# A change to a kernel

A Trainium2 kernel in Tile. Each change is traced through the code before it is run; then its result is given, and at the end why.

## The inputs

From the reference program:

~~~python
D_MODEL = 1024
BATCH = 1
SEQ = 1024
DEPTH = 1
PLE_DIM = 256
SB_HEADS = 8
SB_HEAD_DIM = 64
SB_WIDTH = SB_HEADS * SB_HEAD_DIM
SB_BLOCK = 128
ML_HEADS = 4
ML_HEAD_DIM = 128
ML_WIDTH = ML_HEADS * ML_HEAD_DIM
ML_CHUNK = 128
CONV_WIDTH = 4
PEER_HEADS = 8
PEER_KEYS = 128
PEER_EXPERTS = PEER_KEYS * PEER_KEYS
PEER_QDIM = 256
PEER_HALF = PEER_QDIM // 2
PEER_TOPK = 16
PEER_BLOCK = 128
ALPHA = (2.0 * DEPTH) ** 0.25
BETA = (8.0 * DEPTH) ** -0.25
LN_EPS = 1e-5
IN_SIZES = (SB_WIDTH, SB_WIDTH, SB_WIDTH, ML_WIDTH, ML_WIDTH, ML_WIDTH, ML_WIDTH, ML_HEADS, ML_HEADS, D_MODEL, D_MODEL)
IN_WIDTH = sum(IN_SIZES)
kernel_name = 'hybrid_stickbreak_mlstm_peer_deepnorm'
_first_inputs = setup_inputs
~~~

The reference program's inputs, by name, type and shape:

~~~text
x: float32 [1, 1024, 1024]
p: float32 [1, 1, 1024, 256]
ln0_g: float32 [1024]
ln0_b: float32 [1024]
w_in: float32 [1, 1024, 5640]
b_igate: float32 [1, 4]
b_fgate: float32 [1, 4]
conv_w: float32 [1, 4, 1024]
conv_b: float32 [1, 1024]
w_branch_sb: float32 [1, 512, 1024]
w_branch_ml: float32 [1, 512, 1024]
w_out: float32 [1, 1024, 1024]
ln1_g: float32 [1, 1024]
ln1_b: float32 [1, 1024]
peer_wq: float32 [1, 1024, 2048]
peer_k1: float32 [1, 128, 128]
peer_k2: float32 [1, 128, 128]
peer_u: float32 [1, 16384, 1024]
peer_v: float32 [1, 16384, 1024]
w_ple_gate: float32 [1, 1024, 1024]
w_ple: float32 [1, 256, 1024]
ln2_g: float32 [1, 1024]
ln2_b: float32 [1, 1024]
~~~

## The kernel

This version passes the check below. Parts that the changes do not touch are left out, as marked.

~~~python
import math
from contextlib import ExitStack
from itertools import chain
import concourse.bass as bass
import concourse.tile as tile
from concourse import mybir
from concourse._compat import with_exitstack
from concourse.masks import make_identity
F32 = mybir.dt.float32
F32R = mybir.dt.float32r
U32 = mybir.dt.uint32
U16 = mybir.dt.uint16
AF = mybir.ActivationFunctionType
OP = mybir.AluOpType
AX = mybir.AxisListType
D = 1024
S = 1024
P = 128
NTB = S // P
NH = 8
NM = 4
NE = 16384
ALPHA = 2.0 ** 0.25
LN_EPS = 1e-5
NEG = -(2.0 ** 100)
LOW = -3.0e38
ROW_US = 1.7
CD = 20
ED = 1
RANKS = [(0, 0, 1, 16), (16, 1, 2, 8), (24, 2, 3, 5), (29, 3, 4, 4), (33, 4, 5, 3), (36, 5, 8, 2), (42, 8, 16, 1)]
NC50 = 50
BLOCKS = [(0, 1), (2, 3, 4), (5, 6, 7)]
DENSE = (7, 3, 4)
OFF = (0, 256, 0)
DOFF = 256
SLOTS = 5
W = 384
TABLES = {AF.Exp: "natural_log_exp_and_others", AF.Ln: "natural_log_exp_and_others",
          AF.Sigmoid: "sigmoid_and_others", AF.Gelu: "gelu_and_others"}
class Merge:
    def __init__(self, *gens):
        self.live = [[0.0, i, g] for i, g in enumerate(gens)]
    def __iter__(self):
        now = 0.0
        while self.live:
            e = min(self.live, key=lambda x: x[:2])
            try:
                e[0] += next(e[2])
            except StopIteration:
                self.live.remove(e)
                continue
            t = min(x[0] for x in self.live)
            yield max(0.0, t - now)
            now = max(now, t)
class Stream:
    def __init__(self, load, ahead):
        self.items, self.load, self.ahead = [], load, ahead
        self.n, self.out = 0, []
    def get(self, ap):
        assert self.items[self.n] is ap
        while len(self.out) < len(self.items) and len(self.out) <= self.n + self.ahead:
            self.out.append(self.load(self.items[len(self.out)]))
        self.n += 1
        return self.out[self.n - 1]
@with_exitstack
def body(ctx: ExitStack, tc: tile.TileContext, a, out):
    nc = tc.nc
    sb = ctx.enter_context(tc.tile_pool(name="sb", bufs=1))
    ps = ctx.enter_context(tc.tile_pool(name="ps", bufs=1, space=bass.MemoryType.PSUM))
    dr = ctx.enter_context(tc.tile_pool(name="dr", bufs=1, space=bass.MemoryType.DRAM))
    vec, pe, pool, dma = nc.vector, nc.tensor, nc.gpsimd, nc.sync
    def order(after, before, kind=mybir.DependencyClass.NoSync):
        tc.add_manual_dep(after.ins, before.ins.name,
                          mybir.DependencyInfo(kind, mybir.DependencyReason.DATA), reason="order")
    class Chain:
        def __init__(self, depth):
            self.depth, self.past = depth, []
        def __getattr__(self, op):
            def f(*args, **kw):
                x = getattr(vec, op)(*args, **kw)
                self.past.append(x)
                if len(self.past) > self.depth:
                    order(x, self.past.pop(0), mybir.DependencyClass.Sync)
                return x
            return f
    class Act:
        table = load = None
        used = []
        switches = 0
        def activation(self, o, i, f, **kw):
            want = TABLES.get(f)
            if want and want != self.table:
                self.load, self.table = nc.scalar.preload_act_table_set(want), want
                self.switches += 1
                for x in self.used:
                    order(self.load, x)
                self.used = []
            x = nc.scalar.activation(o, i, f, **kw)
            if want:
                order(x, self.load)
                self.used.append(x)
        def loose(self, o, i, f):
            x = nc.scalar.activation(o, i, f)
            if self.table not in (None, TABLES[f]):
                order(nc.scalar.preload_act_table_set(self.table), x)
        def copy(self, o, i):
            nc.scalar.activation(o, i, AF.Copy)
    act = Act()
    def T(shape, dt, tag, bufs=1):
        return sb.tile(shape, dt, name=tag, tag=tag, bufs=bufs)
    def PT(tag, shape=(P, 512)):
        return ps.tile(list(shape), F32, name=tag, tag=tag, bufs={"g": 4, "z": 2, "m": 2}[tag])
    def big(name, shape):
        return sb.tile(list(shape), F32, name=name, tag="big", bufs=1)
    def c6(name, shape=(P, 4, W)):
        return sb.tile(list(shape), F32, name=name, tag="c6", bufs=2)
    def c4(name, shape=(P, D)):
        return sb.tile(list(shape), F32, name=name, tag="c4", bufs=7)
    def c2(name, shape=(P, 512)):
        return sb.tile(list(shape), F32, name=name, tag="c2", bufs=12)
# ... lines 121 to 128 left out
    tmp = c2("tmp")
    pool.affine_select(tmp[:, :P], zero[:, :P], pattern=[[-1, P]], compare_op=OP.is_gt, fill=NEG, base=0,
                       channel_multiplier=1)
    maskz = T([P, P], F32R, "maskz")
    vec.tensor_copy(maskz, tmp[:, :P])
    tmp = c2("tmp")
    pool.affine_select(tmp[:, :P], zero[:, :P], pattern=[[1, P]], compare_op=OP.is_ge, fill=NEG, base=0,
                       channel_multiplier=-1)
    maskm = T([P, P], F32R, "maskm")
# ... lines 138 to 140 left out
    iota50 = T([P, NC50], F32, "iota50")
    pool.iota(iota50, pattern=[[1, NC50]], base=0, channel_multiplier=0, allow_small_or_imprecise_dtypes=True)
    iota128 = T([P, P], F32, "iota128")
    pool.iota(iota128, pattern=[[1, P]], base=0, channel_multiplier=0, allow_small_or_imprecise_dtypes=True)
    convw = T([P, 8, 4], F32, "convw")
    dma.dma_start(convw, a["convw"])
    convb = T([P, 8], F32, "convb")
    dma.dma_start(convb, a["convb"])
    bif = T([64, 1], F32, "bif")
    dma.dma_start(bif[0:NM], a["b_i"])
    dma.dma_start(bif[32:32 + NM], a["b_f"])
    k12 = T([P, 2, P], F32, "k12")
    dma.dma_start(k12, a["k12"])
    def load_piece(ap):
        wf = T([P] + list(ap.shape[1:]), F32, "wf", 8)
        dma.dma_start(wf, ap)
        return wf
    stream = Stream(load_piece, 4)
    def resident(t, w=W):
        return lambda pc: t[:, 2 * pc:2 * pc + 2, :w]
    def gemm(unit, other, blocks, evac, wide, width):
        npc = len(unit)
        acc = [PT("g") for _ in blocks]
        for pc in range(npc):
            w = stream.get(unit[pc])
            o = other(pc)
            for n, b in enumerate(blocks):
                c = slice(b * P, (b + 1) * P)
                for kk in range(2):
                    first, last = pc == 0 and kk == 0, pc == npc - 1 and kk == 1
                    if wide:
                        pe.matmul(acc[n], o[:, kk, c], w[:, kk, :], start=first, stop=last)
                    else:
                        pe.matmul(acc[n][:, :width], w[:, kk, c], o[:, kk, :], start=first, stop=last)
            us = len(blocks) * 8 * (width * 0.4167 + 3) * 1e-3
            if pc < npc - 1:
                yield us
        for n in range(len(acc)):
            evac(n, acc[n])
        yield us
    def load_ln(i):
        r = []
        for n in "gb":
            src = a[f"ln{i}_{n}"]
            t = c4(f"ln{n}_")
            dma.dma_start(t, bass.AP(tensor=src.tensor, offset=src.offset, ap=[[0, P], [1, D]]))
            r.append(t)
        return r
    def layer_norm(xs, g, b):
        n = len(xs)
        st = T([P, 3, 2, 6], F32, "st", 2)
        mv = T([P, 3, 2], F32, "mv", 2)
        for i, xt in enumerate(xs):
            for c in range(2):
                vec.bn_stats(st[:, i, c, :], xt[:, c * 512:(c + 1) * 512])
            vec.bn_aggr(mv[:, i, :], st[:, i])
        r = T([P, 3, 3], F32, "rs", 2)
        ve, r0, r1 = (r[:, i, :n] for i in range(3))
        vec.tensor_scalar(ve, mv[:, :n, 1], LN_EPS, None, op0=OP.add)
        vec.tensor_scalar(r0.bitcast(U32), ve.bitcast(U32), 1, 0x7fffff00, op0=OP.logical_shift_right,
                          op1=OP.bitwise_xor)
        vec.tensor_scalar(r0, r0, 2.0 ** -65.5675, None, op0=OP.mult)
        for _ in range(3):
            vec.tensor_tensor(r1, r0, r0, op=OP.mult)
            vec.tensor_tensor(r1, r1, ve, op=OP.mult)
            vec.tensor_scalar(r1, r1, -0.5, 1.5, op0=OP.mult, op1=OP.add)
            vec.tensor_tensor(r0, r0, r1, op=OP.mult)
        for i, xt in enumerate(xs):
            vec.scalar_tensor_tensor(xt, xt, mv[:, i, 0:1], g, op0=OP.subtract, op1=OP.mult)
        for i, xt in enumerate(xs):
            vec.scalar_tensor_tensor(xt, xt, r[:, 1, i:i + 1], b, op0=OP.mult, op1=OP.add)
            yield i
    def transpose_to(xt, xT, b):
        for q in range(2):
            pt = PT("m")
            for k in range(4):
                pe.transpose(pt[:, k * P:(k + 1) * P], xt[:, (4 * q + k) * P:(4 * q + k + 1) * P], ident)
            c = (slice(None), slice(4 * q, 4 * q + 4), slice(b * P, (b + 1) * P))
            act.copy(xT[c], pt.rearrange("p (k t) -> p k t", k=4))
    h1Ts = T([P, 8, SLOTS * P], F32, "h1T")
    halo = T([P, 8, 3], F32, "halo")
    vec.memset(halo, 0.0)
    Cst = []
    for h in range(NM):
        t = T([P, 129], F32, f"C{h}")
        vec.memset(t, 0.0)
        Cst.append(t)
    mprev = T([NM, 1], F32, "mprev")
    vec.memset(mprev, 0.0)
    h0d = dr.tile([S, D], F32, name="h0d")
    h1d = dr.tile([S, D], F32, name="h1d")
    kTd = dr.tile([4, P, S], F32, name="kTd")
    vSd = dr.tile([4, P, NTB, P], F32, name="vSd")
    gated = [dr.tile([16, P, len(b) * P], F32, name=f"gated{i}") for i, b in enumerate(BLOCKS)]
    ogd = dr.tile([NTB, P, 512], F32, name="ogd")
    based = dr.tile([S, D], F32, name="based")
    ND = len(DENSE)
    Gd = dr.tile([ND, 8, 2, P, 64, 16], F32, name="Gd")
    def units(name):
        ap = a[name]
        return [[ap[u, pc] for pc in range(ap.shape[1])] for u in range(ap.shape[0])]
    plan = []
    def planned(name, order=None):
        us = units(name)
        r = []
        for u in (range(len(us)) if order is None else order):
            stream.items += us[u]
            r.append(us[u])
        return r
    for i, blk in enumerate(BLOCKS):
        q = {"main": planned("wmain", (3, 4, 6, 1, 2, 0, 5)), "gate": planned("wgate"), "sb": planned("wbsb"),
             "ml": planned("wbml"), "out": planned("wout"), "q": planned("wq"), "ple": []}
        for u in range(2):
            q["ple"].append((planned("wpg", (u,))[0], planned("wple", (u,))[0]))
        plan.append(q)
    experts = [(a["uE"][e], a["v"][e * P:(e + 1) * P, :]) for e in range(P)]
    stream.items += [x for e in experts for x in e]
    class Blk:
        pass
    blks = []
    for i, tbs in enumerate(BLOCKS):
        o = Blk()
        o.i, o.tbs, o.n, o.w, o.t0, o.q = i, tbs, len(tbs), len(tbs) * P, tbs[0] * P, plan[i]
        o.h1T = h1Ts[:, :, OFF[i]:OFF[i] + o.w]
        blks.append(o)
    def pre(o):
        g, b = load_ln(0)
        o.big = big("hcy", (P, 3, 8, W))
        o.hT, o.cqk, o.yT = (o.big[:, i] for i in range(3))
        for j in range(o.n):
            xt = c4("xt")
            r = slice(o.t0 + j * P, o.t0 + (j + 1) * P)
            dma.dma_start(xt, a["x"][r, :])
            for _ in layer_norm([xt], g, b):
                yield 4.0
            dma.dma_start(h0d[r, :], xt)
            transpose_to(xt, o.hT, j)
            yield 3.0
    def project(o):
        w, t0, hT = o.w, o.t0, o.hT
        rh = resident(hT, w)
        wiff = c2("wiff", (P, 8, 64))
        vec.memset(wiff[:, :, :36], 0.0)
        for c in range(2):
            dma.dma_start(wiff[:, :, 32 * c:32 * c + 4], a["wif"][:, :, 4 * c:4 * c + 4])
        pg = PT("m")
        for k in range(8):
            pe.matmul(pg[:36, :w], wiff[:, k, :36], hT[:, k, :w], start=k == 0, stop=k == 7)
        o.g = T([36, W], F32, "ifg", 1)[:, :w]
        F = slice(32, 32 + NM)
        fl = c2("fl")[:, :w]
        vec.tensor_scalar(o.g[0:NM], pg[0:NM, :w], bif[0:NM], None, op0=OP.add)
        vec.tensor_scalar(o.g[F], pg[F, :w], bif[F], None, op0=OP.add)
        act.activation(fl[F], o.g[F], AF.Abs)
        act.activation(fl[F], fl[F], AF.Exp, scale=-1.0)
        act.activation(fl[F], fl[F], AF.Ln, bias=1.0)
        vec.scalar_tensor_tensor(o.g[F], o.g[F], 0.0, fl[F], op0=OP.min, op1=OP.subtract)
        yield 24 * w * 0.42e-3
        o.qT = c6("qT")
        o.vx = T([P, 3, NM, 129], F32, "vx", 1)
        vec.memset(o.vx[:, :, :, 128:129], 1.0)
        def ev_conv(m, p_):
            raw = c2("raw")
            vec.tensor_copy(raw[:, 0:3], halo[:, m, :])
            act.activation(raw[:, 3:3 + w], p_[:, :w], AF.Copy)
            vec.tensor_copy(halo[:, m, :], raw[:, w:w + 3])
            y = c2("cy")[:, :w]
            act.activation(y, raw[:, 3:3 + w], AF.Identity, bias=convb[:, m:m + 1], scale=convw[:, m, 0:1])
            for j in range(1, 4):
                vec.scalar_tensor_tensor(y, raw[:, 3 - j:3 - j + w], convw[:, m, j:j + 1], y,
                                         op0=OP.mult, op1=OP.add)
            sg = c2("csg")[:, :w]
            act.activation(sg, y, AF.Sigmoid)
            vec.scalar_tensor_tensor(o.cqk[:, m, :w], y, 1.0 if m < 4 else 128.0 ** -0.5, sg,
                                     op0=OP.mult, op1=OP.mult)
        wm = o.q["main"]
        yield from gemm(wm[0], rh, range(4), ev_conv, False, w)
        yield from gemm(wm[1], rh, range(4), lambda m, p_: ev_conv(m + 4, p_), False, w)
        def stored(dst, n, func=AF.Copy):
            def f(m, p_):
                t = c2("stored")[:, :n]
                act.activation(t, p_[:, :n], func)
                d = dst(m)
                dma.dma_start(d, t if len(d.shape) == 2 else t.rearrange("p (a b) -> p a b", a=4))
            return f
        tb = o.tbs
        yield from gemm(wm[2], rh, range(o.n), stored(lambda n: ogd[tb[n]], 512, AF.Sigmoid), True, 512)
        yield from gemm(wm[3], rh, range(4), stored(lambda m: kTd[m, :, t0:t0 + w], w), False, w)
        yield from gemm(wm[4], rh, range(o.n), stored(
            lambda n: vSd[:, :, tb[n], :].rearrange("a p d -> p a d"), 512), True, 512)
        yield from gemm(wm[5], rh, range(4), lambda m, p_: act.activation(o.qT[:, m, :w], p_[:, :w], AF.Copy),
                        False, w)
        o.stored = stored
    def values(o):
        yield from gemm(o.q["main"][6], resident(o.hT, o.w), range(o.n), lambda n, p_: act.activation(
            o.vx[:, n, :, 0:128], p_.rearrange("p (h d) -> p h d", h=NM), AF.Copy), True, 512)
    def gates(o):
        rh = resident(o.hT, o.w)
        for i in range(4):
            yield from gemm(o.q["gate"][i], rh, range(4),
                            o.stored(lambda m, i=i: gated[o.i][i * 4 + m], o.w), False, o.w)
    def attention(o):
        o.os = c6("osT")
        kl = o.t0 + o.w
        work = []
        for pr in range(4):
            for j in range(o.n):
                for e in range(2):
                    nb = o.tbs[j] + 1
                    cs = [(4, nb - 4), (0, 4)] if nb > 4 else [(0, nb)]
                    row = {"pr": pr, "j": j, "e": e, "nb": nb, "carry": 0.0, "done": [], "n": len(cs)}
                    work += [(row, lo, n, i == 0) for i, (lo, n) in enumerate(cs)]
        kv = {}
        def load(pr):
            kt = c4("kt")
            dma.dma_start(kt[:, :kl], kTd[pr, :, :kl])
            vt = c4("vt", (P, NTB, P))
            dma.dma_start(vt[:, :kl // P, :], vSd[pr, :, :kl // P, :])
            kv[pr] = kt, vt
        load(0)
        live = {}
        def s1(k):
            row, lo, n, first = work[k]
            pr, w = row["pr"], n * P
            if pr + 1 not in kv and pr < 3:
                load(pr + 1)
            rows = slice(row["e"] * 64, row["e"] * 64 + 64)
            tsl = slice(row["j"] * P, (row["j"] + 1) * P)
            pz = PT("z")
            pe.matmul(pz[:, :w], o.qT[rows, pr, tsl], kv[pr][0][rows, lo * P:lo * P + w], start=True, stop=True)
            if first:
                pe.matmul(pz[:, w - P:w], identr, maskz, start=False, stop=True, skip_group_check=True)
            sp = c2("asp")[:, :w]
            act.activation(sp, pz[:, :w], AF.Abs, scale=0.125)
# ... lines 375 to 379 left out
        def s2(k):
            row = work[k][0]
            pz, sp, rt = live[k]
            vec.tensor_tensor_scan(sp[:, ::-1], sp[:, ::-1], rt[:, ::-1], row["carry"], OP.add, OP.add)
            row["carry"] = sp[:, 0:1]
            vec.scalar_tensor_tensor(rt, pz, 0.125, sp, op0=OP.mult, op1=OP.subtract)
            act.activation(rt, rt, AF.Exp)
        def s3(k):
            row, lo, n, first = work[k]
            rt = live.pop(k)[2]
            pw = PT("m")
            for s in range(n):
                pe.transpose(pw[:, s * P:(s + 1) * P], rt[:, s * P:(s + 1) * P], ident)
            wT = c2("awT")
            act.copy(wT[:, :n * P], pw[:, :n * P])
            row["done"].append((lo, n, wT))
# ... lines 396 to 409 left out
        N = len(work)
# ... lines 411 to 420 left out
    def mlstm(o):
        li, lf, cqk, vx = o.g[0:NM], o.g[32:32 + NM], o.cqk, o.vx
        for j in range(o.n):
# ... lines 424 to 426 left out
            R = c2("mR", (P, 4, P))
            bcum, M, nM = (R[0:NM, i, :] for i in (1, 2, 3))
            R = R[0:68, 0, :]
            vec.memset(R, 0.0)
            G = R[0:NM, :]
# ... lines 432 to 463 left out
            E = c2("mE", (P, NM, P))
# ... lines 465 to 476 left out
            for hp in range(2):
# ... lines 478 to 492 left out
                for e in range(2):
                    h = 2 * hp + e
                    pe.matmul(pC[:, e, :], kn[:, h, :], vx[:, j, h, :], start=True, stop=True)
                for e in range(2):
                    h = 2 * hp + e
# ... lines 498 to 500 left out
            dn = T([P, NM], F32, "mdn", 2)
            act.activation(dn, nd[:, :, 128], AF.Abs)
            vec.tensor_tensor(dn, dn, ae[:, 1, :], op=OP.max)
            vec.reciprocal(dn, dn)
# ... lines 505 to 510 left out
            for h in range(NM):
                pe.transpose(po[:, h * P:(h + 1) * P], om[:, h, :], ident)
            act.activation(cqk[:, 0:4, tsl], po.rearrange("p (k t) -> p k t", k=4), AF.Copy)
            yield 2.0
    def branch(o):
        w = o.w
        yT = o.yT
        for br, src in enumerate((o.os, o.cqk)):
            for u in range(2):
                def ev(m, p_):
                    gt = c2("gtl")[:, :w]
                    dma.dma_start(gt, gated[o.i][8 * br + u * 4 + m])
                    act.activation(gt, gt, AF.Sigmoid)
                    yt = yT[:, u * 4 + m, :w]
                    if br == 0:
                        vec.tensor_tensor(yt, p_[:, :w], gt, op=OP.mult)
                    else:
                        vec.tensor_tensor(gt, p_[:, :w], gt, op=OP.mult)
                        vec.tensor_tensor(yt, yt, gt, op=OP.add)
                yield from gemm(o.q["sb" if br == 0 else "ml"][u], resident(src, w),
                                range(4), ev, False, w)
        mx = [c4("mx") for _ in range(o.n)]
        for j in range(o.n):
            dma.dma_start(mx[j], h0d[o.t0 + j * P:o.t0 + (j + 1) * P, :])
        g, b = load_ln(1)
        wo = [[stream.get(p) for p in o.q["out"][u]] for u in range(2)]
        for n in range(o.n):
            for u in range(2):
                acc = PT("g")
                for k in range(8):
                    pe.matmul(acc, yT[:, k, n * P:(n + 1) * P], wo[u][k // 2][:, k % 2, :],
                              start=k == 0, stop=k == 7)
                c = slice(u * 512, (u + 1) * 512)
                vec.scalar_tensor_tensor(mx[n][:, c], mx[n][:, c], ALPHA, acc, op0=OP.mult, op1=OP.add)
                yield 7.0
            for _ in layer_norm([mx[n]], g, b):
                dma.dma_start(h1d[o.t0 + n * P:o.t0 + (n + 1) * P, :], mx[n])
                transpose_to(mx[n], o.h1T, n)
                yield 1.0
    def keys(o):
        w = o.w
        r1 = resident(o.h1T, w)
        o.VI = [(T([P, 2, NH, 16], F32, "V", 3), T([P, 2, NH, 16], U16, "I", 3)) for _ in range(o.n)]
        def ev_q(u):
            def f(m, p_):
                hh = u * 4 + m
                head, half = hh // 2, hh % 2
                q = c2("pq")[:, :w]
                act.activation(q, p_[:, :w], AF.Copy)
                psc = PT("m")
                for j in range(o.n):
                    pe.matmul(psc[:, j * P:(j + 1) * P], q[:, j * P:(j + 1) * P], k12[:, half, :],
                              start=True, stop=True)
                sc = c2("sc", (P, 4, P))
                act.activation(sc[:, :o.n], psc[:, :w].rearrange("p (j n) -> p j n", j=o.n), AF.Copy)
                for j in range(o.n):
                    V, I = o.VI[j]
                    v, i = V[:, half, head, :], I[:, half, head, :]
                    vec.max(v[:, 0:8], sc[:, j, :])
                    vec.max_index(i[:, 0:8], v[:, 0:8], sc[:, j, :])
                    vec.match_replace(sc[:, j, :], v[:, 0:8], sc[:, j, :], LOW)
                    vec.max(v[:, 8:16], sc[:, j, :])
                    vec.max_index(i[:, 8:16], v[:, 8:16], sc[:, j, :])
            return f
        for u in range(4):
            yield from gemm(o.q["q"][u], r1, range(4), ev_q(u), False, w)
    def embed(o):
        r1 = resident(o.h1T, o.w)
        pTf = c4("pTf", (P, 2, 512))[:, :, :o.w]
        dma.dma_start(pTf, a["pT"][:, :, o.t0:o.t0 + o.w])
        for u in range(2):
            c = slice(u * 512, (u + 1) * 512)
            gs = [c2("gs") for _ in range(o.n)]
            yield from gemm(o.q["ple"][u][0], r1, range(o.n),
                            lambda n, p_: act.activation(gs[n], p_, AF.Sigmoid), True, 512)
            def ev_p(n, p_):
                r = slice(o.t0 + n * P, o.t0 + (n + 1) * P)
                h = c2("h1p")
                dma.dma_start(h, h1d[r, c])
                vec.tensor_tensor(gs[n], gs[n], p_, op=OP.mult)
                vec.scalar_tensor_tensor(h, h, ALPHA, gs[n], op0=OP.mult, op1=OP.add)
                dma.dma_start(based[r, c], h)
            yield from gemm(o.q["ple"][u][1], lambda pc: pTf, range(o.n), ev_p, True, 512)
    chosen = {}
    cvec, evec = Chain(CD), Chain(ED)
    def choose(o, tbs):
        for tb in tbs:
            j = tb - o.tbs[0]
            V, I = o.VI[j]
            t4 = c2("top", (P, 4, P))
            fI = t4[:, 0:2, :].rearrange("p a (h k) -> p a h k", h=NH)
            ts = t4[:, 2, :].rearrange("p (h k) -> p h k", h=NH)
# ... lines 603 to 607 left out
            for of, a0, a1, nb in RANKS:
                na = a1 - a0
                for dst, src in ((cv, V), (ci, fI)):
                    d = dst[:, :, of:of + na * nb]
                    if na == 1:
                        cvec.tensor_tensor(d, src[:, 0, :, a0:a1].to_broadcast([P, NH, nb]), src[:, 1, :, 0:nb],
                                          op=OP.add)
                    elif nb == 1:
                        cvec.tensor_tensor(d, src[:, 0, :, a0:a1], src[:, 1, :, 0:1].to_broadcast([P, NH, na]),
                                          op=OP.add)
                    else:
                        cvec.tensor_tensor(d.rearrange("p h (a b) -> p h a b", b=nb),
                                          src[:, 0, :, a0:a1, None].to_broadcast([P, NH, na, nb]),
                                          src[:, 1, :, None, 0:nb].to_broadcast([P, NH, na, nb]), op=OP.add)
            yield 2.0
            pos = T([P, NH, 16], U32, "pos", 1)
# ... lines 624 to 634 left out
            for h in range(NH):
                eq = c4("eq", (P, 16, NC50))
                cvec.tensor_tensor(eq, iota50[:, None, :].to_broadcast([P, 16, NC50]),
                                  fp[:, h, :, None].to_broadcast([P, 16, NC50]), op=OP.is_equal)
                cvec.tensor_tensor(eq, eq, ci[:, h, None, :].to_broadcast([P, 16, NC50]), op=OP.mult)
                cvec.tensor_reduce(idf[:, h, :], eq, axis=AX.X, op=OP.add)
                yield 2.6
            vidx = T([P, P], U32, "vidx", 5)
            cvec.tensor_copy(vidx, idf.rearrange("p h k -> p (h k)"))
            gt = T([P, NH, 16], F32, "gt", 5)
            cvec.tensor_tensor(gt, ts, ts[:, :, 0:1].to_broadcast([P, NH, 16]), op=OP.subtract)
            act.loose(gt, gt, AF.Exp)
            sm = T([P, NH], F32, "sm", 1)
            cvec.tensor_reduce(sm, gt, axis=AX.X, op=OP.add)
            cvec.reciprocal(sm, sm)
            cvec.tensor_tensor(gt, gt, sm[:, :, None].to_broadcast([P, NH, 16]), op=OP.mult)
            if tb in DENSE:
                yield from spread(DENSE.index(tb), vidx, gt)
            else:
                chosen[tb] = vidx, gt
                ex.add(tb)
                yield 1.0
    def spread(d, vidx, gt):
        sel = T([P, 3, P], F32, "sel", 1)
        f = c2("self", (P, 2, P))
        ii = c2("seli", (P, 2, P)).bitcast(U32)
        vec.tensor_scalar(ii[:, 0], vidx, 7, None, op0=OP.logical_shift_right)
        vec.tensor_scalar(ii[:, 1], vidx, 127, None, op0=OP.bitwise_and)
        vec.tensor_copy(f, ii)
        pt = PT("m", (P, 4, P))
        pe.transpose(pt[:, 0], f[:, 0], ident)
        pe.transpose(pt[:, 1], f[:, 1], ident)
        pe.transpose(pt[:, 2], gt.rearrange("p h k -> p (h k)"), ident)
        act.copy(sel, pt[:, 0:3])
        yield 2.0
        for q in range(8):
            st = [c4("stage", (P, 64, 16)) for _ in range(2)]
            for t in range(q * 16, q * 16 + 16, 4):
                A, B = (c2(n, (P, 4, P)) for n in ("ohA", "ohB"))
                pg = PT("z", (P, 4, P))
                for k in range(4):
                    c = slice(t + k, t + k + 1)
                    vec.tensor_scalar(A[:, k], iota128, sel[:, 0, c], sel[:, 2, c], op0=OP.is_equal, op1=OP.mult)
                    pool.tensor_scalar(B[:, k], iota128, sel[:, 1, c], None, op0=OP.is_equal)
                    pe.matmul(pg[:, k], B[:, k], A[:, k], start=True, stop=True)
                for i in range(2):
                    act.copy(st[i][:, :, t % 16:t % 16 + 4],
                             pg[:, :, i * 64:(i + 1) * 64].rearrange("p k i -> p i k"))
                yield 2.0
            for i in range(2):
                dma.dma_start(Gd[d, q, i], st[i])
    def dense():
        w = ND * P
        acc = [[PT("g"), PT("g")], [PT("g"), PT("g")], [PT("z"), PT("z")]]
        gp = big("gp", (P, 3, 8 * ND, 8, 16))
        todo = []
        def back(e, y, wv):
            for d in range(ND):
                for c in range(2):
                    pe.matmul(acc[d][c], y[:, d * P:(d + 1) * P], wv[:, c * 512:(c + 1) * 512],
                              start=e == 0, stop=e == P - 1)
        for e in range(P):
            r = e // 8 % 3
            if e % 8 == 0:
                i, k = divmod(e, 64)
                dma.dma_start(gp[:, r], Gd[:, :, i, :, k:k + 8, :].rearrange("d q p i t -> p (d q) i t"))
            wu = stream.get(experts[e][0])
            wv = stream.get(experts[e][1])
            pu = PT("m")
            for k in range(8):
                pe.matmul(pu[:, :w], wu[:, k, :], h1Ts[:, k, DOFF:DOFF + w], start=k == 0, stop=k == 7)
            y = c2("y")[:, :w]
            act.activation(y, pu[:, :w], AF.Gelu)
            y3 = y.rearrange("p (a t) -> p a t", t=16)
            vec.tensor_tensor(y3, y3, gp[:, r, :, e % 8, :], op=OP.mult)
            todo.append((e, y, wv))
            if len(todo) > 1:
                back(*todo.pop(0))
            yield 10.4
        back(*todo.pop(0))
        g, b = load_ln(2)
        hs = []
        for d, tb in enumerate(DENSE):
            h = c4("accd")
            dma.dma_start(h, based[tb * P:(tb + 1) * P, :])
            for c in range(2):
                cs = slice(c * 512, (c + 1) * 512)
                vec.tensor_tensor(h[:, cs], h[:, cs], acc[d][c], op=OP.add)
            hs.append(h)
        for d in layer_norm(hs, g, b):
            dma.dma_start(out[DENSE[d] * P:(DENSE[d] + 1) * P, :], hs[d])
            yield 1.0
    K = 6
    class Experts:
        def __init__(self):
            self.todo, self.ready, self.gens = [], [], []
            self.e = self.v = None
            self.fifo = []
        def add(self, tb):
            self.todo.append(tb)
        def row(self, idx, s, use):
            vr = T([P, D], F32, "vr", K)
            pool.indirect_dma_start(out=vr, out_offset=None, in_=use[0],
                                    in_offset=bass.IndirectOffsetOnAxis(ap=idx[:, s:s + 1], axis=0))
            self.fifo.append((vr, use[1]))
            while len(self.fifo) >= K:
                self.pop()
        def pop(self):
            vr, f = self.fifo.pop(0)
            f(vr)
        def flush(self):
            while self.fifo:
                self.pop()
        def first(self, tb):
            vidx, gt = chosen[tb]
            w = T([P, P], F32, "w", 2)
            h = c4("h1r")
            dma.dma_start(h, h1d[tb * P:(tb + 1) * P, :])
            for s in range(P):
                self.row(vidx, s, (a["u"], lambda vr, s=s: evec.scalar_tensor_tensor(
                    vr, vr, 1.0, h, op0=OP.mult, op1=OP.mult, accum_out=w[:, s:s + 1])))
                yield ROW_US
            self.flush()
            self.ready.append((tb, w, vidx, gt))
        def second(self, tb, w, vidx, gt):
            act.loose(w, w, AF.Gelu)
            vec.tensor_tensor(w, w, gt.rearrange("p h k -> p (h k)"), op=OP.mult)
            acc = c4("acc")
            dma.dma_start(acc, based[tb * P:(tb + 1) * P, :])
# ... lines 764 to 787 left out
    ex = Experts()
    def main():
        yield from pre(blks[0])
        for i, o in enumerate(blks):
# ... lines 792 to 815 left out
def _pieces(w):
    k, n = w.shape
    return w.reshape(k // 256, 2, P, n // 512, 512).transpose(3, 0, 2, 1, 4)
# ... lines 819 to 846 left out
def _np_stack(parts):
    import numpy as np
    return np.stack(parts, axis=1)
def kernel(**inputs):
# ... lines 851 to 855 left out
    for name, v in layout({k: np.asarray(v) for k, v in inputs.items()}).items():
        v = np.ascontiguousarray(v)
        arrays[f"in_{name}_dram"] = v
        aps[name] = nc.dram_tensor(f"in_{name}_dram", v.shape, mybir.dt.from_np(v.dtype), kind="ExternalInput").ap()
    out = nc.dram_tensor("out_0_dram", (S, D), F32, kind="ExternalOutput").ap()
# ... lines 861 to 865 left out
~~~

## The check

Each version is built for the chip and then run in the instruction-level simulator with its race detector on. The run must end, and the outputs must be finite and agree with the reference within bounds. A version can fail by a data race, a semaphore race, a deadlock, NaN or inf, wrong values, a read of memory that it has not written, or a refusal by the build. The simulator fills memory that was never written with NaN and refuses most reads of bytes that still belong to an earlier tile. Tile gives a tile its slot at its first write; tiles of one tag take their slots in the order in which the code first writes them, while other ready work may be reordered; a deadlock over slots is found when the kernel is built.

## Change 1, to the kernel above

~~~diff
--- before.py
+++ after.py
@@ -27,11 +27,14 @@
 ROW_US = 1.7
 CD = 20
 ED = 1
+K = 6
 RANKS = [(0, 0, 1, 16), (16, 1, 2, 8), (24, 2, 3, 5), (29, 3, 4, 4), (33, 4, 5, 3), (36, 5, 8, 2), (42, 8, 16, 1)]
 NC50 = 50
 BLOCKS = [(0, 1), (2, 3, 4), (5, 6, 7)]
 DENSE = (7, 3, 4)
 OFF = (0, 256, 0)
+FAST = {0}
+FASTQ = {0}
 DOFF = 256
 SLOTS = 5
 W = 384
@@ -53,13 +56,16 @@
             yield max(0.0, t - now)
             now = max(now, t)
 class Stream:
-    def __init__(self, load, ahead):
-        self.items, self.load, self.ahead = [], load, ahead
-        self.n, self.out = 0, []
+    def __init__(self, load, split, ahead):
+        self.items, self.load, self.split, self.ahead = [], load, split, ahead
+        self.n, self.raw, self.out = 0, [], []
     def get(self, ap):
-        assert self.items[self.n] is ap
-        while len(self.out) < len(self.items) and len(self.out) <= self.n + self.ahead:
-            self.out.append(self.load(self.items[len(self.out)]))
+        assert self.items[self.n][0] is ap
+        while len(self.out) < len(self.items) and len(self.out) <= self.n + 1:
+            while len(self.raw) < len(self.items) and len(self.raw) <= self.n + self.ahead:
+                self.raw.append(self.load(self.items[len(self.raw)][0]))
+            i = len(self.out)
+            self.out.append(self.split(self.raw[i]) if self.items[i][1] else [self.raw[i]])
         self.n += 1
         return self.out[self.n - 1]
 @with_exitstack
@@ -151,13 +157,40 @@
     dma.dma_start(bif[32:32 + NM], a["b_f"])
     k12 = T([P, 2, P], F32, "k12")
     dma.dma_start(k12, a["k12"])
+    def split(src, hi, lo):
+        act.activation(hi, src, AF.Copy)
+        vec.tensor_tensor(lo, src, hi, op=OP.subtract)
     def load_piece(ap):
         wf = T([P] + list(ap.shape[1:]), F32, "wf", 8)
         dma.dma_start(wf, ap)
         return wf
-    stream = Stream(load_piece, 4)
-    def resident(t, w=W):
-        return lambda pc: t[:, 2 * pc:2 * pc + 2, :w]
+    def split_piece(wf):
+        hl = [T([P, 2, 512], F32R, "wf", 8) for _ in range(2)]
+        split(wf, *hl)
+        return hl
+    stream = Stream(load_piece, split_piece, 4)
+    def mm(o, l, r, first, last):
+        if len(l) == 1:
+            pe.matmul(o, l[0], r[0], start=first, stop=last)
+        else:
+            pe.matmul(o, l[0], r[0], start=first, stop=False)
+            pe.matmul(o, l[0], r[1], start=False, stop=False)
+            pe.matmul(o, l[1], r[0], start=False, stop=last)
+    class Plain:
+        def __init__(self, t):
+            self.t = t
+        def put(self, q, c, src):
+            act.copy(self.t[:, 4 * q:4 * q + 4, c], src)
+        def __call__(self, pc):
+            return [self.t[:, 2 * pc:2 * pc + 2, :]]
+    class Halves:
+        def __init__(self):
+            self.hl = [[T([P, 4, 2 * P], F32R, "vr", K) for _ in range(2)] for _ in range(2)]
+        def put(self, q, c, src):
+            split(src, self.hl[0][q][:, :, c], self.hl[1][q][:, :, c])
+        def __call__(self, pc):
+            i = pc % 2 * 2
+            return [t[pc // 2][:, i:i + 2, :] for t in self.hl]
     def gemm(unit, other, blocks, evac, wide, width):
         npc = len(unit)
         acc = [PT("g") for _ in blocks]
@@ -169,9 +202,9 @@
                 for kk in range(2):
                     first, last = pc == 0 and kk == 0, pc == npc - 1 and kk == 1
                     if wide:
-                        pe.matmul(acc[n], o[:, kk, c], w[:, kk, :], start=first, stop=last)
+                        mm(acc[n], [t[:, kk, c] for t in o], [t[:, kk, :] for t in w], first, last)
                     else:
-                        pe.matmul(acc[n][:, :width], w[:, kk, c], o[:, kk, :], start=first, stop=last)
+                        mm(acc[n][:, :width], [t[:, kk, c] for t in w], [t[:, kk, :] for t in o], first, last)
             us = len(blocks) * 8 * (width * 0.4167 + 3) * 1e-3
             if pc < npc - 1:
                 yield us
@@ -215,8 +248,7 @@
             pt = PT("m")
             for k in range(4):
                 pe.transpose(pt[:, k * P:(k + 1) * P], xt[:, (4 * q + k) * P:(4 * q + k + 1) * P], ident)
-            c = (slice(None), slice(4 * q, 4 * q + 4), slice(b * P, (b + 1) * P))
-            act.copy(xT[c], pt.rearrange("p (k t) -> p k t", k=4))
+            xT.put(q, slice(b * P, (b + 1) * P), pt.rearrange("p (k t) -> p k t", k=4))
     h1Ts = T([P, 8, SLOTS * P], F32, "h1T")
     halo = T([P, 8, 3], F32, "halo")
     vec.memset(halo, 0.0)
@@ -240,21 +272,21 @@
         ap = a[name]
         return [[ap[u, pc] for pc in range(ap.shape[1])] for u in range(ap.shape[0])]
     plan = []
-    def planned(name, order=None):
+    def planned(name, order=None, fast=False):
         us = units(name)
         r = []
         for u in (range(len(us)) if order is None else order):
-            stream.items += us[u]
+            stream.items += [(p, fast) for p in us[u]]
             r.append(us[u])
         return r
     for i, blk in enumerate(BLOCKS):
-        q = {"main": planned("wmain", (3, 4, 6, 1, 2, 0, 5)), "gate": planned("wgate"), "sb": planned("wbsb"),
-             "ml": planned("wbml"), "out": planned("wout"), "q": planned("wq"), "ple": []}
+        q = {"main": planned("wmain", (3, 4, 6, 1, 2, 0, 5), i in FAST), "gate": planned("wgate", None, i in FAST), "sb": planned("wbsb"),
+             "ml": planned("wbml"), "out": planned("wout"), "q": planned("wq", None, i in FASTQ), "ple": []}
         for u in range(2):
-            q["ple"].append((planned("wpg", (u,))[0], planned("wple", (u,))[0]))
+            q["ple"].append((planned("wpg", (u,), i in FASTQ)[0], planned("wple", (u,))[0]))
         plan.append(q)
     experts = [(a["uE"][e], a["v"][e * P:(e + 1) * P, :]) for e in range(P)]
-    stream.items += [x for e in experts for x in e]
+    stream.items += [(x, False) for e in experts for x in e]
     class Blk:
         pass
     blks = []
@@ -262,11 +294,13 @@
         o = Blk()
         o.i, o.tbs, o.n, o.w, o.t0, o.q = i, tbs, len(tbs), len(tbs) * P, tbs[0] * P, plan[i]
         o.h1T = h1Ts[:, :, OFF[i]:OFF[i] + o.w]
+        o.h1 = Plain(o.h1T)
         blks.append(o)
     def pre(o):
         g, b = load_ln(0)
         o.big = big("hcy", (P, 3, 8, W))
-        o.hT, o.cqk, o.yT = (o.big[:, i] for i in range(3))
+        o.hT, o.cqk, o.yT = (o.big[:, i, :, :o.w] for i in range(3))
+        o.hT = Halves() if o.i in FAST else Plain(o.hT)
         for j in range(o.n):
             xt = c4("xt")
             r = slice(o.t0 + j * P, o.t0 + (j + 1) * P)
@@ -278,14 +312,18 @@
             yield 3.0
     def project(o):
         w, t0, hT = o.w, o.t0, o.hT
-        rh = resident(hT, w)
+        rh = hT
         wiff = c2("wiff", (P, 8, 64))
         vec.memset(wiff[:, :, :36], 0.0)
         for c in range(2):
             dma.dma_start(wiff[:, :, 32 * c:32 * c + 4], a["wif"][:, :, 4 * c:4 * c + 4])
+        wif = [wiff]
+        if o.i in FAST:
+            wif = [T([P, 8, 64], F32R, "c2", 12) for _ in range(2)]
+            split(wiff[:, :, :36], *[t[:, :, :36] for t in wif])
         pg = PT("m")
         for k in range(8):
-            pe.matmul(pg[:36, :w], wiff[:, k, :36], hT[:, k, :w], start=k == 0, stop=k == 7)
+            mm(pg[:36, :w], [t[:, k, :36] for t in wif], [t[:, k % 2, :] for t in hT(k // 2)], k == 0, k == 7)
         o.g = T([36, W], F32, "ifg", 1)[:, :w]
         F = slice(32, 32 + NM)
         fl = c2("fl")[:, :w]
@@ -332,10 +370,10 @@
                         False, w)
         o.stored = stored
     def values(o):
-        yield from gemm(o.q["main"][6], resident(o.hT, o.w), range(o.n), lambda n, p_: act.activation(
+        yield from gemm(o.q["main"][6], o.hT, range(o.n), lambda n, p_: act.activation(
             o.vx[:, n, :, 0:128], p_.rearrange("p (h d) -> p h d", h=NM), AF.Copy), True, 512)
     def gates(o):
-        rh = resident(o.hT, o.w)
+        rh = o.hT
         for i in range(4):
             yield from gemm(o.q["gate"][i], rh, range(4),
                             o.stored(lambda m, i=i: gated[o.i][i * 4 + m], o.w), False, o.w)
@@ -527,13 +565,15 @@
                     else:
                         vec.tensor_tensor(gt, p_[:, :w], gt, op=OP.mult)
                         vec.tensor_tensor(yt, yt, gt, op=OP.add)
-                yield from gemm(o.q["sb" if br == 0 else "ml"][u], resident(src, w),
+                yield from gemm(o.q["sb" if br == 0 else "ml"][u], Plain(src),
                                 range(4), ev, False, w)
         mx = [c4("mx") for _ in range(o.n)]
         for j in range(o.n):
             dma.dma_start(mx[j], h0d[o.t0 + j * P:o.t0 + (j + 1) * P, :])
         g, b = load_ln(1)
-        wo = [[stream.get(p) for p in o.q["out"][u]] for u in range(2)]
+        if o.i in FASTQ:
+            o.h1 = Halves()
+        wo = [[stream.get(p)[0] for p in o.q["out"][u]] for u in range(2)]
         for n in range(o.n):
             for u in range(2):
                 acc = PT("g")
@@ -545,11 +585,11 @@
                 yield 7.0
             for _ in layer_norm([mx[n]], g, b):
                 dma.dma_start(h1d[o.t0 + n * P:o.t0 + (n + 1) * P, :], mx[n])
-                transpose_to(mx[n], o.h1T, n)
+                transpose_to(mx[n], o.h1, n)
                 yield 1.0
     def keys(o):
         w = o.w
-        r1 = resident(o.h1T, w)
+        r1 = o.h1
         o.VI = [(T([P, 2, NH, 16], F32, "V", 3), T([P, 2, NH, 16], U16, "I", 3)) for _ in range(o.n)]
         def ev_q(u):
             def f(m, p_):
@@ -575,7 +615,7 @@
         for u in range(4):
             yield from gemm(o.q["q"][u], r1, range(4), ev_q(u), False, w)
     def embed(o):
-        r1 = resident(o.h1T, o.w)
+        r1 = o.h1
         pTf = c4("pTf", (P, 2, 512))[:, :, :o.w]
         dma.dma_start(pTf, a["pT"][:, :, o.t0:o.t0 + o.w])
         for u in range(2):
@@ -590,7 +630,7 @@
                 vec.tensor_tensor(gs[n], gs[n], p_, op=OP.mult)
                 vec.scalar_tensor_tensor(h, h, ALPHA, gs[n], op0=OP.mult, op1=OP.add)
                 dma.dma_start(based[r, c], h)
-            yield from gemm(o.q["ple"][u][1], lambda pc: pTf, range(o.n), ev_p, True, 512)
+            yield from gemm(o.q["ple"][u][1], lambda pc: [pTf], range(o.n), ev_p, True, 512)
     chosen = {}
     cvec, evec = Chain(CD), Chain(ED)
     def choose(o, tbs):
@@ -649,18 +689,20 @@
             cvec.reciprocal(sm, sm)
             cvec.tensor_tensor(gt, gt, sm[:, :, None].to_broadcast([P, NH, 16]), op=OP.mult)
             if tb in DENSE:
-                yield from spread(DENSE.index(tb), vidx, gt)
+                yield from spread(tb, vidx, gt)
             else:
                 chosen[tb] = vidx, gt
                 ex.add(tb)
                 yield 1.0
-    def spread(d, vidx, gt):
+    def spread(tb, vidx, gt):
+        d = DENSE.index(tb)
         sel = T([P, 3, P], F32, "sel", 1)
         f = c2("self", (P, 2, P))
         ii = c2("seli", (P, 2, P)).bitcast(U32)
         vec.tensor_scalar(ii[:, 0], vidx, 7, None, op0=OP.logical_shift_right)
         vec.tensor_scalar(ii[:, 1], vidx, 127, None, op0=OP.bitwise_and)
         vec.tensor_copy(f, ii)
+        last = tb in BLOCKS[-1]
         pt = PT("m", (P, 4, P))
         pe.transpose(pt[:, 0], f[:, 0], ident)
         pe.transpose(pt[:, 1], f[:, 1], ident)
@@ -675,7 +717,13 @@
                 for k in range(4):
                     c = slice(t + k, t + k + 1)
                     vec.tensor_scalar(A[:, k], iota128, sel[:, 0, c], sel[:, 2, c], op0=OP.is_equal, op1=OP.mult)
-                    pool.tensor_scalar(B[:, k], iota128, sel[:, 1, c], None, op0=OP.is_equal)
+                    if last and k > 1:
+                        act.activation(B[:, k], iota128, AF.Abs, bias=sel[:, 1, c], scale=-1.0)
+                    else:
+                        pool.tensor_scalar(B[:, k], iota128, sel[:, 1, c], None, op0=OP.is_equal)
+                if last:
+                    act.activation(B[:, 2:4], B[:, 2:4], AF.Relu, bias=1.0, scale=-1.0)
+                for k in range(4):
                     pe.matmul(pg[:, k], B[:, k], A[:, k], start=True, stop=True)
                 for i in range(2):
                     act.copy(st[i][:, :, t % 16:t % 16 + 4],
@@ -698,8 +746,8 @@
             if e % 8 == 0:
                 i, k = divmod(e, 64)
                 dma.dma_start(gp[:, r], Gd[:, :, i, :, k:k + 8, :].rearrange("d q p i t -> p (d q) i t"))
-            wu = stream.get(experts[e][0])
-            wv = stream.get(experts[e][1])
+            wu = stream.get(experts[e][0])[0]
+            wv = stream.get(experts[e][1])[0]
             pu = PT("m")
             for k in range(8):
                 pe.matmul(pu[:, :w], wu[:, k, :], h1Ts[:, k, DOFF:DOFF + w], start=k == 0, stop=k == 7)
@@ -724,7 +772,6 @@
         for d in layer_norm(hs, g, b):
             dma.dma_start(out[DENSE[d] * P:(DENSE[d] + 1) * P, :], hs[d])
             yield 1.0
-    K = 6
     class Experts:
         def __init__(self):
             self.todo, self.ready, self.gens = [], [], []
~~~

### Trace

1. The diff, hunk by hunk.
 - Constants: `K = 6` moves to module level; `FAST = {0}` and `FASTQ = {0}` are new.
 - `Stream`: keeps `raw` and `out` lists; items become (ap, fast) pairs; results become lists of one or two tiles.
 - Helpers: `split`, `split_piece` (F32R, tag "wf", 8 slots), `mm`, `Plain`, and `Halves` (four F32R tiles, tag "vr"). `resident` is removed.
 - `gemm`: calls `mm` over lists.
 - `transpose_to`: calls `xT.put`.
 - `planned` and `plan`: carry fast flags.
 - `pre`: slices `o.big` to `:o.w`, and `hT` becomes `Halves` or `Plain`.
 - `project`: `wif` may be split into two "c2" tiles.
 - `values`, `gates`, `branch`, `keys`, `embed`: use the new objects; `branch` passes `Plain(src)`.
 - `spread`: in the last block, one-hot columns 2 and 3 are made by ScalarE.
 - `dense`: takes `[0]` of each stream result.

2. Stream slots, tag "wf", 8 slots of 4096 B. The first `get(0)` loads r0 to r4 (5 slots), then split 0 takes 2, making 7. Split 1 takes the eighth, and r0's slot once split 0 has read it. At `get(n)` in steady state the live tiles are r(n+1)..r(n+4), s(n) and s(n+1), so 4+2+2 = 8. Tiles s(n-1) are freed by matmuls that `gemm` traces before the next `get`. The count closes exactly.

3. Does `wo` in `branch` deadlock? It holds 8 plain pieces. At its last `get`, q0 to q3 raws and the q0 split are also requested, but their first writes come after all eight `wo` loads in code order. They wait for slots that the out matmuls free, and those matmuls need none of the q tiles. `Copy` is not in `TABLES`, so the waiting split adds no table-order edge. No cycle is visible.

4. Tag "vr", 6 slots. The tile `[P, 4, 256]` is 4096 B, the same as `[P, D]`. `Halves` for hT takes 4. `Halves` for h1 takes 2 free slots and 2 from hT, whose last readers are `values` and `gates`. The stream assertion puts main and gate pieces before out pieces, so those readers are traced earlier. Later gathers that take a slot of the `Halves` for h1 wait for the `wpg` matmuls of `embed`, which need no vr row in the printed code. The merge inside `main` is left out, so its exact interleaving stays open.

5. Indices of `Halves`. `put(q, c, src)` writes hi to `hl[0][q]` and lo to `hl[1][q]`. For pc = 0, 1, 3 the call reads tile 0 rows 0:2, tile 0 rows 2:4 and tile 1 rows 2:4, so k = 2pc and 2pc+1. Block 0 has j = 0, 1, filling columns 0:256. Every byte read has been written.

6. Operand legality of `split`. In `put`, VectorE reads one PSUM input (`src`) and one SBUF input (`hi`), within the Trainium skill's PSUM page limit of one PSUM tensor input. ScalarE and VectorE both read that bank, and Tile orders same-bank pairs. The split `wif` writes `:36` and the matmul reads `:36`.

7. Do list lengths and dtypes match in `mm`? For block 0, main, gate, q and wpg are split and meet `Halves`. The sb, ml, out and wple pieces are plain and meet plain tensors. For blocks 1 and 2 every list has length 1. The start flag is set on the first of the three products only. This pairing holds.

8. `h1Ts` is no longer written for block 0. `dense` reads columns 256:640. Block 1 writes 256:640 and block 2 writes 0:384, so tb 3, 4 and 7 are all covered. Block 0's columns are not needed there.

9. Widths after `resident` is gone. The old form was `t[:, 2 * pc:2 * pc + 2, :w]`; the new one is `return [self.t[:, 2 * pc:2 * pc + 2, :]]`. Every tensor handed to `Plain` must therefore already be w wide.
 - hT, cqk and yT: cut by `o.big[:, i, :, :o.w]`.
 - h1T: cut by `OFF[i]:OFF[i] + o.w`.
 - pTf: cut by `[:, :, :o.w]`.
 - `o.os`: set by `o.os = c6("osT")`, whose default shape is `(P, 4, W)` with W = 384. The hunks leave that line alone, and the line offset is 38 both before and after `attention`, so no insertion hides there.

10. Following `o.os` for block 0: tbs (0, 1), n = 2, w = 256. In `branch`, br = 0, u = 0, the call is `gemm(..., Plain(src), range(4), ev, False, w)`. With pc = 0, kk = 0 this issues `pe.matmul(acc[0][:, :256], w[:, 0, 0:128], o[:, 0, :])`. The output is [128, 256] and the moving operand is [128, 384]. The product has 384 columns, which do not fit the 256-column output pattern. Before the change `:w` made both 256. Blocks 1 and 2 have w = 384 and agree.

11. Could the extra columns be harmless? Attention writes token columns by block, j = 0, 1, so nothing printed fills 256:384 of this tile for block 0. Even an unchecked matmul would touch unwritten or stale bytes. The mismatch in shape is met earlier, while instructions are built. Lines 396 to 420 of attention are partly left out; only a reassignment of `o.os` there would change this.

12. `spread`, last block. `Abs` with scale -1 and bias `sel[:, 1, c]` gives |sel - iota|, and `Relu(1 - x)` gives 1 at zero and 0 at integers of 1 or more. Columns 2 and 3 are both written before the `B[:, 2:4]` read, and the matmuls follow. The one-hot is exact.

13. Weighing: slots, halves, dtypes and the one-hot close. The missing `:w` on `o.os` is certain on every schedule and lies in code traced at build time. The expected first failure is a refusal of the 256-against-384 matmul. Should no shape check exist, a read of unwritten columns would come next.

Verdict before the run: the build refuses it (chance of passing: 8 in 100).

### Result

The version was refused by the build.

~~~text
AssertionError: matmul output free dimension mismatch: expected 384 (rhs free dimension), but got 256
  line 842, in main: yield from branch(o)
  line 568, in branch: yield from gemm(o.q["sb" if br == 0 else "ml"][u], Plain(src),
  line 207, in gemm: mm(acc[n][:, :width], [t[:, kk, c] for t in w], [t[:, kk, :] for t in o], first, last)
  line 174, in mm: pe.matmul(o, l[0], r[0], start=first, stop=last)
~~~

## Trying a fix

Step 10 found it: 384 is the moving operand's width, taken from `o.os = c6("osT")`, and 256 is the output's, from block 0's `w`. `Plain(src)` in `branch` lost the `:w` of `resident(src, w)`; the cut belongs there.

~~~diff
--- before.py
+++ after.py
@@ -566,5 +566,5 @@
                         vec.tensor_tensor(gt, p_[:, :w], gt, op=OP.mult)
                         vec.tensor_tensor(yt, yt, gt, op=OP.add)
-                yield from gemm(o.q["sb" if br == 0 else "ml"][u], Plain(src),
+                yield from gemm(o.q["sb" if br == 0 else "ml"][u], Plain(src[:, :, :w]),
                                 range(4), ev, False, w)
         mx = [c4("mx") for _ in range(o.n)]
~~~

The cut makes both sides 256 columns in block 0 and leaves 384 in blocks 1 and 2. `o.cqk` is already `w` wide, so its cut changes nothing; the other `Plain` operands are cut where they are made. No tile is added. What remains is a fault that the refusal hid: the "vr" slots shared by `Halves` and the gathers, under the left-out interleaving in `main`, or the exact closing count of "wf". Passing is the likelier outcome. Chance of passing: 77 in 100.

The patched version passed the check.

The run confirms that the width of `o.os` was the fault, and that the slot counts build and run. The patched version was not run on a chip. The patch cures the fault for the check: block 0's matmul now gets operands of matching width. It gives up nothing of the change and adds no order. Cutting at `o.os = c6("osT")` would likely serve too, though left-out lines of `attention` use that tile.

## Why change 1 failed

Outside the FP8 DoubleRow mode, a matmul's output must have as many free columns as its moving operand; that rule comes from the builder's message. Before the change, `resident` applied it at the point of use by slicing to `:w`, so a tensor allocated at the full W was safe to hand over. `Plain.__call__` cuts no columns, so each tensor must arrive already cut.

On a chip. The build refuses this version, so no program exists and nothing reaches a chip.

The trace in hindsight. Steps 9 and 10 decided it: step 9 found that `o.os` keeps width W, and step 10 ran block 0 to the mismatch that the message reports. Steps 4, 9 and 11 leaned on left-out lines of `main` and `attention`; the message settles the width of `o.os`. The refusal left the slot counts of steps 2 to 4 untested; the patched version, which differs in one slice only, builds and runs with them. The runs showed no second fault.

To carry over. When a helper that sliced its operand to a width is replaced by one that takes the operand whole, check the width at which every tensor is passed to it, using a block whose width is below the allocated one.
